# A change to a kernel

A Trainium2 kernel in raw Bass for eight cores. Each change is traced through the code before it is run; then its result is given, and at the end why.

## The inputs

From the reference program:

~~~python
D_MODEL = 1024
BATCH = 8
SEQ = 2048
DEPTH = 1
DEC_BATCH = 128
DEC_SEQ = 1
PAST_LEN = 16384
PAGE_SIZE = 128
MIX_WIDTH = D_MODEL
POOL_WINDOWS = (2, 4, 8, 16)
POOL_GROUPS = len(POOL_WINDOWS)
POOL_WIDTH = MIX_WIDTH // 2
POOL_GC = POOL_WIDTH // POOL_GROUPS
POOL_HIST = max(POOL_WINDOWS) - 1
CONV_WIDTH = MIX_WIDTH - POOL_WIDTH
CONV_HEADS = 8
CONV_K = 3
IN_COLS = POOL_WIDTH + 3 * CONV_WIDTH
D_FF = 2816
PLE_DIM = 256
EPS = 1e-6
kernel_name = "hybrid_pool_shortconv_convffn_step"
def setup_inputs(seed: int = 0) -> dict:
    key = jax.random.key(seed)
    ks = iter(jax.random.split(key, 32))
    f32 = jnp.float32
    nrm = lambda shape, s=1.0: (jax.random.normal(next(ks), shape, f32) * s)
    gain = lambda shape: 1.0 + 0.05 * jax.random.normal(next(ks), shape, f32)
    return {
        "x_prompt": nrm((BATCH, SEQ, D_MODEL)),
        "x_sample": nrm((DEC_BATCH, DEC_SEQ, D_MODEL)),
        "state_pool": nrm((DEPTH, DEC_BATCH, POOL_HIST, POOL_WIDTH)),
        "state_conv": nrm((DEPTH, DEC_BATCH, CONV_K - 1, CONV_WIDTH)),
        "state_ffn": nrm((DEPTH, DEC_BATCH, CONV_K - 1, 2 * D_FF)),
        "p_prompt": nrm((DEPTH, BATCH, SEQ, PLE_DIM)),
        "p_sample": nrm((DEPTH, DEC_BATCH, DEC_SEQ, PLE_DIM)),
        "g_mix": gain((DEPTH, D_MODEL)),
        "w_in": nrm((DEPTH, D_MODEL, IN_COLS), D_MODEL ** -0.5),
        "w_pool": nrm((DEPTH, POOL_GROUPS, POOL_GC, POOL_GC), POOL_GC ** -0.5),
        "pool_scale": gain((DEPTH, POOL_WIDTH)),
        "conv_w": nrm((DEPTH, CONV_K, CONV_WIDTH), CONV_K ** -0.5),
        "conv_b": nrm((DEPTH, CONV_WIDTH), 0.02),
        "w_out": nrm((DEPTH, MIX_WIDTH, D_MODEL), MIX_WIDTH ** -0.5),
        "g_ffn": gain((DEPTH, D_MODEL)),
        "w_up": nrm((DEPTH, D_MODEL, 2 * D_FF), D_MODEL ** -0.5),
        "ffn_conv_w": nrm((DEPTH, CONV_K, 2 * D_FF), CONV_K ** -0.5),
        "ffn_conv_b": nrm((DEPTH, 2 * D_FF), 0.02),
        "w_down": nrm((DEPTH, D_FF, D_MODEL), D_FF ** -0.5),
        "g_ple": gain((DEPTH, D_MODEL)),
        "w_ple_gate": nrm((DEPTH, D_MODEL, D_MODEL), D_MODEL ** -0.5),
        "w_ple_proj": nrm((DEPTH, PLE_DIM, D_MODEL), PLE_DIM ** -0.5),
        "g_final": gain((D_MODEL,)),
    }
~~~

## The kernel

This version passes the check below. Parts that the changes do not touch are left out, as marked.

~~~python
import numpy as np
from contextlib import ExitStack
import concourse.bass as bass
import concourse.mybir as mybir
from concourse.bass_utils import run_bass_kernel_spmd
F32 = mybir.dt.float32
F32R = mybir.dt.float32r
AF = mybir.ActivationFunctionType
ALU = mybir.AluOpType
NCORES = 8
NPROMPT = 2048
NS = 16
BW = 416
BN = (416, 416, 416, 408, 408)
BO = (0, 416, 832, 1248, 1656)
NBLK = 5
LASTB = 4
NPR_LAST = BN[LASTB] - NS
TILES = ((0, 1, 2), (3, 4))
# ... lines 20 to 26 left out
ROWW = 432
NSCR = 9
# ... lines 29 to 31 left out
NRS = 5
EPS = 1e-6
GM, GF, GP, GFIN, PSC, CW, CB, FW, FB, NV = 0, 8, 16, 24, 32, 36, 48, 52, 184, 228
# ... lines 35 to 43 left out
    def tick(self, *name):
        self.n += 1
        assert name not in self.at, name
        self.at[name] = self.n
        return 1
# ... lines 49 to 56 left out
    def wait_ge(self, sem, count):
        if self.seen.get(sem.name, 0) < count:
            self.seen[sem.name] = count
            self.e.wait_ge(sem, count)
# ... lines 61 to 72 left out
def pair_of(subs, b):
    return next(S for S in subs if b in S)
def down_groups(t):
    return ((0, 1), (2, 3), (4, 5), (6, 7)) if t == 0 else ((0, 1, 2), (3, 4), (5, 6), (7,))
PROJ_AT = ({(1, 0): (((0, 1), 0),), (1, 1): (((0, 1), 1),), (2, 0): (((2,), 0),), (2, 1): (((2,), 1),),
# ... lines 78 to 85 stand in the diff
PROJ_ORDER = (0, 1, 2, 4, 5, 6, 3, 7)
X4S = (4, 5, 6, 7)
GSQ = (0, 1, 2, 3, 6, 7, 0, 1)
FOLDED = (("mix", 3), ("mix", 4), ("fin", 2))
PLACE = (0, 1, 2, 3, 4, 5, 1, 3)
# ... lines 91 to 96 left out
X_PIECE = {0: (0, 0, 1, 1, 2, 2, 3, 3), 1: (4, 4, 4, 4, 5, 5, 8, 8), 2: (6,) * 4 + (7,) * 4, 3: (11,) * 8, 4: (10,) * 8}
def sums_len(g):
    return 2 + g
def chained(kind, b):
    return kind in ("ffn", "ple") and b not in (2, LASTB)
def norm_plan():
# ... lines 103 to 109 stand in the diff
    return out
NORMS = norm_plan()
class Homes:
    def __init__(self):
        self.bank, self.bank_before = {}, {}
        self.scr, self.scr_before = {}, {}
        self.root, self.root_before = {}, {}
# ... lines 117 to 121 left out
    def take_banks(self, n, *name):
        for i in list(self.cool):
            self.cool[i] -= n
            if self.cool[i] <= 0:
                del self.cool[i]
        p = self.next["ps"]
        for _ in range(16):
            if n == 2 and p % 2:
                p = (p + 1) % 8
            if not any((p + i) in self.held or (p + i) in self.cool for i in range(n)):
                break
            p = (p + 1) % 8
        else:
            raise AssertionError("banks")
        self.next["ps"] = (p + n) % 8
        self.bank[name] = p
        self.bank_before[name] = tuple(self.had.get(("ps", p + i)) for i in range(n))
        for i in range(n):
            self.had["ps", p + i] = name
        return p
    def hold_stat(self, *name):
        for c in (7, 6, 5, 4):
            if c not in self.held:
                self.held.add(c)
                self.bank[("st",) + name] = c
                self.bank_before[("st",) + name] = (self.had.get(("ps", c)),)
                self.had["ps", c] = ("st",) + name
                return
        raise AssertionError("stat banks")
    def rest_stat(self, *name):
        c = self.bank[("st",) + name]
        self.held.discard(c)
        self.cool[c] = 5
    def ring(self, what, n):
        s = self.next[what]
        for _ in range(n):
# ... lines 158 to 162 left out
    def take_scr(self, *name, keep=False):
        s = self.ring("scr", NSCR)
        self.scr[name] = s
        self.scr_before[name] = self.had.get(("scr", s))
        self.had["scr", s] = name
        if keep:
            self.kept["scr"].add(s)
# ... lines 170 to 172 left out
    def take_root(self, *name):
        s = self.ring("rs", NRS)
        self.root[name] = s
        self.root_before[name] = self.had.get(("rs", s))
        self.had["rs", s] = name
        self.kept["rs"].add(s)
    def give_root(self, *name):
        self.kept["rs"].discard(self.root[name])
    def walk(self):
# ... lines 182 to 189 stand in the diff
            for pi in range(3):
                for n, (j, S) in enumerate(up_order(t, pi)):
                    for q in range(2):
                        self.take_banks(len(S), "up", q, j, S)
                        if pi == 0 and n == 0 and q == 0:
                            self.rest_stat("ffn", TILES[t][-1])
                        self.take_scr("up", q, j, S)
# ... lines 197 to 214 left out
            for bi, b in enumerate(TILES[t]):
                self.hold_stat("ple", b)
                if t == 0 and bi == 1:
                    self.hold_stat("mix", 4)
                self.walk_proj(t, "pd", b)
            for bi, b in enumerate(TILES[t]):
                self.walk_gate(t, bi, b)
# ... lines 222 to 239 stand in the diff
                        pass
    def sums(self, S, g):
        self.take_scr("sum0", S, g, keep=True)
        self.take_scr("sum1", S, g, keep=True)
        yield
        for _ in range(g):
# ... lines 246 to 284 left out
        for _ in more:
# ... lines 286 to 288 left out
        bi = blks.index(b)
# ... lines 290 to 328 left out
def build_pass(found):
    nc = bass.Bass("TRN2", target_bir_lowering=False, dynamic_dma_scratch_size=2048)
    homes = Homes()
    PE, ACT, DVE, POOL = (Tally(found and found[i]) for i in range(4))
# ... lines 333 to 364 left out
    with es:
        def sb(name, shape, dt=F32):
            return es.enter_context(nc.sbuf_tensor(name, shape, dt))
# ... lines 368 to 370 left out
        SCR = sb("SCR", [128, NSCR, 2, ROWW])
        WS = sb("WS", [128, NW, WCOL], F32R)
        RS = sb("RS", [128, NRS, BW])
# ... lines 374 to 376 left out
        EPSV = sb("EPSV", [128, 1])
# ... lines 378 to 387 left out
        PS = es.enter_context(nc.psum_tensor("PS", [128, 8, 512], F32))
        def sem(name):
            return es.enter_context(nc.semaphore(name))
        pe_done, act_done, dve_done, pool_done = (sem(n + "_done") for n in ("pe", "act", "dve", "pool"))
        vec_landed, wp_landed, state_landed, side_out = (
            sem(n) for n in ("vec_landed", "wp_landed", "state_landed", "side_out"))
        x_landed = [sem("x_landed%d" % i) for i in range(12)]
# ... lines 395 to 398 left out
        RAW = R[:, RSLOT[3], :, :].rearrange("p k c -> p (k c)")
        U2 = RAW[:, 0:4 * ROWW].rearrange("p (g c) -> p g c", g=4)
        X4 = SCR[:, 4:8, :, :].rearrange("p s b c -> p (s b) c")
        def vcol(c):
            return VEC[:, c:c + 1]
        def r_at(b, k):
            return R[:, RSLOT[b], k, 0:BN[b]]
        def r_wide(S, k):
            return R[:, RSLOT[S[0]]:RSLOT[S[0]] + len(S), k, 0:BN[S[0]]]
        def h_at(b, k, halo=0):
            return H[:, k, HBASE[b] - halo:HBASE[b] + BN[b]]
        def g_at(b, k):
            o = GSLOT[b] * BW
            return GB[:, k, o:o + BN[b]]
# ... lines 413 to 415 left out
        def scr(i, S, a=0, z=None):
            z = BN[S[0]] if z is None else z
            return SCR[:, i, 0:len(S), 16 + a:16 + z]
        def psv(bank, S, a=0, z=None):
            z = BN[S[0]] if z is None else z
            return PS[:, bank:bank + len(S), a:z]
        def row(S, g, a, z, bi=0, nb=1):
            if S == (2,):
                return U2[:, g:g + 1, 16 + a:16 + z]
            return SCR[:, homes.scr["row", S, g], bi:bi + nb, 16 + a:16 + z]
        def sq_at(kind, b, k):
            if (kind, b) in FOLDED:
                return place_at(kind, b, PLACE[k])
            if kind == "fin":
                o = GSLOT[b] * BW
                return GB[:, GSQ[k], o:o + BN[b]]
            return h_at(b, k)
# ... lines 433 to 442 left out
        def root_at(kind, b):
            if (kind, b) in homes.root:
                return RS[:, homes.root[kind, b], 0:BN[b]]
            return PS[:, homes.bank["st", kind, b], 0:BN[b]]
        def stat_at(kind, b):
            return PS[:, homes.bank["st", kind, b], 0:BN[b]]
        def terms(kind, b):
            if (kind, b) in FOLDED:
                return [("sum", add) for add in last_adds(kind, b)]
            pairs = NORMS[kind, b][0]
# ... lines 453 to 460 left out
        def pe_program(e):
            w = Lane(e)
            ones_taken = {}
            def unit(t, u):
                i = t * NUNIT + u
                w.wait_ge(w_landed[i % NW], 16 * (i // NW + 1))
                return i
# ... lines 468 to 479 left out
            def side_by_side(groups, b, nk, rhs, ready, halo=0, order=None, after=None, late=0):
                order = order or tuple(range(nk))
                early, half = groups[:len(groups) - late], nk // 2
                steps = [(i, early) for i in range(half)] + [(i, groups[-late:]) for i in range(half if late else 0)]
                for i, now in steps + [(i, groups) for i in range(half, nk)]:
                    k = order[i]
                    for name, S, u in now:
                        lhs = w_at(u, nk)
                        for bi, c in enumerate(S):
                            if i == 0:
                                bank_free(name, bi)
                            ready(c, k)
                            ins = e.matmul(PS[:, homes.bank[name] + bi, 0:BN[c] + halo], lhs[:, k, :], rhs(c, k),
                                           start=i == 0, stop=i == nk - 1)
                        if i == nk - 1:
                            ins.then_inc(pe_done, PE.tick(*name))
                            PE.also("unit", u)
                    if after and i in after:
                        after[i]()
            def group(name, S, u, nk, rhs, ready, halo=0, mid=None):
                lhs = w_at(u, nk)
                for bi, c in enumerate(S):
                    bank_free(name, bi)
                    for k in range(nk):
                        ready(c, k)
                        ins = e.matmul(PS[:, homes.bank[name] + bi, 0:BN[c] + halo], lhs[:, k, :], rhs(c, k),
                                       start=k == 0, stop=k == nk - 1)
                        if bi == len(S) - 1 and k == nk - 1:
                            ins.then_inc(pe_done, PE.tick(*name))
                            PE.also("unit", u)
                    if bi == 0 and mid:
                        mid()
            def ones(kind, b, n=8):
                todo = terms(kind, b)
                i = ones_taken.get((kind, b), 0)
                for what, m in todo[i:i + n]:
# ... lines 516 to 528 left out
                    else:
                        w.wait_ge(act_done, ACT("sq", kind, b, m))
                    rhs = place_at(kind, b, m[0]) if what == "sum" else sq_at(kind, b, 2 * m if what == "pair" else m)
                    e.matmul(stat_at(kind, b), ONES[:, :], rhs, start=i == 0,
                             stop=i == len(todo) - 1).then_inc(pe_done, PE.tick("one", kind, b, i))
                    i += 1
                    if i == len(todo):
                        PE.also("stat", kind, b)
                ones_taken[kind, b] = i
            def h_rhs(halo):
                return lambda c, k: h_at(c, k, halo)
            def h_ready(kind, halo=None):
                def ready(c, k):
                    if halo and c in (0, 3):
# ... lines 543 to 560 stand in the diff
                for bi, c in enumerate(S):
                    bank_free(name, bi)
                    w.wait_ge(dve_done, DVE("sum_end", S, g))
# ... lines 564 to 570 stand in the diff
                        group(("cg", j, S), S, unit(t, u), 8, h_rhs(2), ready, halo=2)
                        group(("hv", j, S), S, unit(t, u + 1), 8, h_rhs(2), ready, halo=2)
                        for S_, g in PROJ_AT[t].get((j, si), ()):
                            pool_projection(S_, g)
                        group(("bg", j, S), S, unit(t, u + 2), 8, h_rhs(0), ready)
            def closing(t, b):
                def ready_sums():
                    ones("ffn", b)
# ... lines 579 to 581 left out
            def out_stage(t):
                def ready(c, k):
# ... lines 584 to 598 left out
            def up_stage(t, pi):
                ready = h_ready("ffn", (None, "hsf")[t])
# ... lines 601 to 606 left out
            def g_ready(t, pi):
                def ready(c, k):
# ... lines 609 to 611 left out
            def down_stage(t, pi):
                ready = g_ready(t, pi)
                nk = PARTS[pi][1] - PARTS[pi][0]
                for gi, ocs in enumerate(down_groups(t)):
                    for S in SUBS[t]:
                        if gi == 0:
                            side_by_side([(("dn", pi, oc, S), S, unit(t, DN0[pi] + oc)) for oc in ocs], S, nk, g_at,
                                         ready, late=(0, 1)[t])
# ... lines 620 to 624 left out
            def last_down_stage(t):
                ready = g_ready(t, 2)
                blks = TILES[t]
                for bi, b in enumerate(blks):
                    side_by_side([(("pd", b, oc), (b,), unit(t, DN0[2] + oc)) for oc in range(4)], b, 8, g_at, ready,
                                 after={3: lambda: ones("ple", blks[bi - 1])} if bi else None)
# ... lines 631 to 635 left out
            def gate_stage(t):
                ready = h_ready("ple")
                blks = TILES[t]
                for bi, b in enumerate(blks):
                    for oc in range(8):
# ... lines 641 to 650 left out
                        w.wait_ge(act_done, ACT("half", b))
                        for k in range(2):
                            ins = e.matmul(PS[:, homes.bank["gp", b, oc], 0:BN[b]], wp[:, k, c0:c0 + 128],
                                           g_at(b, 4 + k), start=k == 0, stop=k == 1)
                        ins.then_inc(pe_done, PE.tick("gp", b, oc))
                        PE.also("unit", i)
                        if b not in (2, LASTB) and oc in (5, 7):
                            ones("fin", b, 1)
                        elif b == LASTB and oc >= 3:
                            ones("fin", b, 2 if oc == 7 else 1)
                        if bi and oc == (2, 1)[t]:
# ... lines 662 to 668 stand in the diff
                    up_stage(t, pi)
                    if pi < 2:
                        down_stage(t, pi)
                last_down_stage(t)
                gate_stage(t)
            ones("fin", LASTB)
        def act_program(e):
            w = Lane(e)
            def scr_free(*name):
                old = homes.scr_before[name]
                if old is None:
# ... lines 680 to 685 stand in the diff
                    w.wait_ge(dve_done, DVE("tap", *old[1:]))
                    if LASTB in old[2]:
                        w.wait_ge(pool_done, POOL("cout", old[1]))
                elif old[0] == "cv":
                    w.wait_ge(dve_done, DVE("bg", *old[1:]))
                elif old[0] == "up":
                    w.wait_ge(pool_done, POOL("g", *old[2:]))
                elif old[0] == "gt":
                    w.wait_ge(pool_done, POOL("r", *old[1:]))
                elif old[0] == "x4":
                    w.wait_ge(dve_done, DVE("ap", "mix", 4, 2 * (old[1] - 4) + 1))
            def square(kind, b, k):
                if k in NORMS[kind, b][1]:
                    return
                if kind == "mix":
                    w.wait_ge(x_landed[X_PIECE[b][k]], 16)
                elif kind == "ffn":
                    w.wait_ge(dve_done, DVE("po", b, k))
                elif kind == "ple":
                    w.wait_ge(dve_done, DVE("pd", b, k))
                elif (b, k) == (LASTB, 7):
                    w.wait_ge(dve_done, DVE("r", b, k))
                else:
                    w.wait_ge(pool_done, POOL("r", b, k))
                if k >= 6 and (kind, b) in FOLDED:
                    if kind == "fin":
                        w.wait_ge(dve_done, DVE("pair", kind, b, k - 6))
                    else:
                        w.wait_ge(pool_done, POOL("add", kind, b, *DVE_ADDS[k - 6]))
                elif k >= 6 and kind == "fin":
                    if b != LASTB and k == 7:
                        w.wait_ge(dve_done, DVE("pair", kind, b, 0))
                    else:
                        w.wait_ge(pe_done, PE("one", kind, b, k - 6))
                e.activation(out=sq_at(kind, b, k), in_=norm_in(kind, b, k),
                             func=AF.Square).then_inc(act_done, ACT.tick("sq", kind, b, k))
            def close(kind, b, func=AF.Ln):
                w.wait_ge(pe_done, PE("stat", kind, b))
                e.activation(out=root_at(kind, b), in_=stat_at(kind, b), func=func, bias=EPSV[:, 0:1],
                             scale=1.0 / 1024.0).then_inc(act_done, ACT.tick("close", kind, b))
                if func == AF.Ln:
                    root(kind, b)
            def close_copied(kind, b):
                w.wait_ge(act_done, ACT("close", kind, b))
                e.activation(out=root_at(kind, b), in_=root_at(kind, b),
                             func=AF.Ln).then_inc(act_done, ACT.tick("log", kind, b))
                w.wait_ge(act_done, ACT("log", kind, b))
                root(kind, b)
            def root(kind, b):
                w.wait_ge(act_done, ACT("close", kind, b))
                e.activation(out=root_at(kind, b), in_=root_at(kind, b), func=AF.Exp,
                             scale=-0.5).then_inc(act_done, ACT.tick("root", kind, b))
# ... lines 738 to 766 stand in the diff
            def pool_projection(S, g):
                w.wait_ge(pe_done, PE("pm", S, g))
                w.wait_ge(vec_landed, 16)
                e.activation(out=g_wide(S, g), in_=psv(homes.bank["pm", S, g], S), func=AF.Identity,
                             scale=vcol(PSC + g)).then_inc(act_done, ACT.tick("pm", S, g))
            def conv_stage(t):
                for j in range(4):
                    for si, S in enumerate(conv_subs(t, j)):
# ... lines 775 to 777 left out
                        w.wait_ge(pe_done, PE("cg", j, S))
                        e.activation(out=scr(CG, S, -2), in_=psv(homes.bank["cg", j, S], S, 0, n + 2),
                                     func=AF.Copy).then_inc(act_done, ACT.tick("cg", j, S))
# ... lines 781 to 783 left out
                        e.activation(out=scr(CV, S), in_=scr(CG, S), func=AF.Identity, scale=vcol(CW + 8 + j),
                                     bias=vcol(CB + j)).then_inc(act_done, ACT.tick("cv", j, S))
# ... lines 786 to 798 left out
            def up_stage(t, pi):
                if pi == 0:
                    close("ffn", TILES[t][-1])
                for j, S in up_order(t, pi):
                    n = BN[S[0]]
                    for q in range(2):
                        c = j + 22 * q
                        bk, A = homes.bank["up", q, j, S], homes.scr["up", q, j, S]
# ... lines 807 to 811 left out
                        e.activation(out=scr(A, S), in_=psv(bk, S, 2, n + 2), func=AF.Identity,
                                     scale=vcol(FW + 88 + c),
                                     bias=vcol(FB + c)).then_inc(act_done, ACT.tick("up", q, j, S))
                    A = homes.scr["up", 0, j, S]
# ... lines 816 to 835 left out
            def gate_stage(t):
                blks = TILES[t]
                for bi, b in enumerate(blks):
                    for oc in range(8):
# ... lines 840 to 845 left out
                        e.activation(out=scr(homes.scr["gt", b, oc], (b,)), in_=psv(homes.bank["gt", b, oc], (b,)),
                                     func=AF.Tanh, scale=0.5).then_inc(act_done, ACT.tick("gt", b, oc))
# ... lines 848 to 853 left out
                        if bi and oc == 0:
                            square("fin", blks[bi - 1], 7)
                        if bi and t == 0 and oc == 2:
                            close("fin", blks[bi - 1], AF.Identity)
                        if bi and t == 1 and oc == 1:
                            close("fin", blks[bi - 1])
# ... lines 860 to 870 stand in the diff
                    up_stage(t, pi)
                    if t == 0 and pi == 1:
                        for k in range(8):
                            square("mix", 3, k)
                        close("mix", 3)
                last_down_stage(t)
                gate_stage(t)
            close("fin", LASTB)
        def dve_program(e):
            w = Lane(e)
            def scr_free(*name):
                old = homes.scr_before[name]
                if old is None:
# ... lines 884 to 889 stand in the diff
                    w.wait_ge(dve_done, DVE("tap", *old[1:]))
                    if LASTB in old[2]:
                        w.wait_ge(pool_done, POOL("cout", old[1]))
                elif old[0] == "cv":
                    w.wait_ge(dve_done, DVE("bg", *old[1:]))
                elif old[0] == "up":
                    w.wait_ge(pool_done, POOL("g", *old[2:]))
                elif old[0] == "gt":
                    w.wait_ge(pool_done, POOL("r", *old[1:]))
                elif old[0] == "x4":
                    w.wait_ge(dve_done, DVE("ap", "mix", 4, 2 * (old[1] - 4) + 1))
            def square(kind, b, k):
                w.wait_ge(x_landed[X_PIECE[b][k]], 16)
                x = norm_in(kind, b, k)
                e.tensor_tensor(out=sq_at(kind, b, k), in0=x, in1=x,
                                op=ALU.mult).then_inc(dve_done, DVE.tick("sq", kind, b, k))
            def apply(kind, b, k):
                w.wait_ge(vec_landed, 16)
                w.wait_ge(act_done, ACT("root", kind, b))
                if kind == "mix" and b > 2:
                    w.wait_ge(pe_done, PE("gt", b - 3, 7))
                gain = {"mix": GM, "ffn": GF, "ple": GP, "fin": GFIN}[kind]
                e.scalar_tensor_tensor(out=r_at(b, k) if kind == "fin" else h_at(b, k), in0=norm_in(kind, b, k),
                                       scalar=vcol(gain + k), in1=root_at(kind, b), op0=ALU.mult,
                                       op1=ALU.mult).then_inc(dve_done, DVE.tick("ap", kind, b, k))
            def applies(kind, b, ks):
                for k in ks:
                    apply(kind, b, k)
            def pool_sums(S, g):
# ... lines 919 to 925 stand in the diff
                                op=ALU.add).then_inc(dve_done, DVE.tick("sum", S, g, 0))
                yield
                for i in range(g):
                    sh, lo = 2 << i, 4 << i
# ... lines 930 to 932 left out
                    e.tensor_tensor(out=SCR[:, dst, 0:nb, lo:16 + n], in0=SCR[:, cur, 0:nb, lo:16 + n],
                                    in1=SCR[:, cur, 0:nb, lo - sh:16 + n - sh],
                                    op=ALU.add).then_inc(dve_done, DVE.tick("sum", S, g, i + 1))
# ... lines 936 to 942 left out
                if S[0] == 0:
                    w.wait_ge(pool_done, POOL("invc", g))
                    e.tensor_tensor(out=SCR[:, dst, 0, 0:15], in0=SCR[:, cur, 0, 16:31], in1=INVC[:, g, 0:15],
                                    op=ALU.mult).then_inc(dve_done, DVE.tick("head", g))
# ... lines 947 to 949 left out
                if LASTB in S:
                    us = row(S, g, NPR_LAST, n, S.index(LASTB))[:, 0, :]
                    w.wait_ge(dve_done, DVE("pools", g))
                    e.tensor_tensor(out=SCR[:, dst, 0, 0:NS], in0=us, in1=POOLS[:, g, :],
                                    op=ALU.add).then_inc(dve_done, DVE.tick("sample", g))
                    w.wait_ge(dve_done, DVE("sample", g))
                    e.scalar_tensor_tensor(out=g_at(LASTB, g)[:, NPR_LAST:n], in0=SCR[:, dst, 0, 0:NS], scalar=1.0 / wdw,
                                           in1=us, op0=ALU.mult,
# ... lines 958 to 970 stand in the diff
                                pass
            def beside_conv(t):
                if t == 1:
                    for k in range(8):
                        apply("fin", 0, k)
                        yield
                    yield
# ... lines 978 to 987 stand in the diff
                        next(beside, None)
                for j in range(4):
                    for S in conv_subs(t, j):
                        n = BN[S[0]]
                        nf = FILL_LAST if t == 1 and j == 3 else FILL[t]
                        CG, CV = homes.scr["cg", j, S], homes.scr["cv", j, S]
                        w.wait_ge(act_done, ACT("cg", j, S))
                        w.wait_ge(pe_done, PE("hv", j, S))
                        e.tensor_tensor(out=scr(CG, S, -2), in0=psv(homes.bank["hv", j, S], S, 0, n + 2),
                                        in1=scr(CG, S, -2), op=ALU.mult).then_inc(dve_done, DVE.tick("hv", j, S))
                        some(nf[0])
                        w.wait_ge(act_done, ACT("cv", j, S))
# ... lines 1000 to 1038 left out
            def up_stage(t, pi):
                for i, (j, S) in enumerate(up_order(t, pi)):
                    n = BN[S[0]]
                    first = pi == 0 and i == 0
                    for q in range(2):
                        c = j + 22 * q
                        bk, A = homes.bank["up", q, j, S], homes.scr["up", q, j, S]
# ... lines 1046 to 1065 left out
            def state_bases():
                def bc(c, n):
                    return VEC[:, c:c + n].unsqueeze(2).to_broadcast([128, n, NS])
                s0 = RAW[:, 544:1248].rearrange("p (c s) -> p c s", s=NS)
# ... lines 1070 to 1096 left out
            def down_stage(t, pi):
                for gi, ocs in enumerate(down_groups(t)):
                    for S in SUBS[t]:
                        for oc in ocs:
# ... lines 1101 to 1103 left out
                            bk = homes.bank["dn", pi, oc, S]
# ... lines 1105 to 1110 left out
            def gate_stage(t):
                blks = TILES[t]
                for bi, b in enumerate(blks):
# ... lines 1114 to 1128 left out
                    for oc in range(8):
# ... lines 1130 to 1137 left out
                        if (b, oc) == (LASTB, 7):
                            w.wait_ge(dve_done, DVE("gp", b, oc))
                            e.tensor_tensor(out=r_at(b, oc), in0=SCR[:, T, 0, 16:16 + BN[b]], in1=r_at(b, oc),
                                            op=ALU.add).then_inc(dve_done, DVE.tick("r", b, oc))
                        if b != LASTB and oc in (3, 5, 7):
                            m = oc // 2 - 1
                            w.wait_ge(act_done, ACT("sq", "fin", b, 2 * m + 1))
                            e.tensor_tensor(out=sq_at("fin", b, 2 * m), in0=sq_at("fin", b, 2 * m),
                                            in1=sq_at("fin", b, 2 * m + 1),
                                            op=ALU.add).then_inc(dve_done, DVE.tick("pair", "fin", b, m))
                        if oc in ends:
# ... lines 1149 to 1159 stand in the diff
                    up_stage(t, pi)
                    if pi < 2:
                        down_stage(t, pi)
                proj_stage(t, "pd", "ple")
                gate_stage(t)
            applies("fin", LASTB, range(8))
        def pool_program(e):
            w = Lane(e)
            sent = [0]
            def weights(n):
                for _ in range(n):
                    i = sent[0]
                    if i == NUNIT * len(TILES):
                        return
                    if i >= NW:
                        w.wait_ge(pe_done, PE("unit", i - NW))
                    u, slot = i % NUNIT, i % NW
                    cols = unit_cols[u] * 128
                    e.dma_start(out=WS[:, slot, 0:cols], in_=wst_d[u, :, 0:cols]).then_inc(w_landed[slot], 16)
                    sent[0] += 1
# ... lines 1180 to 1190 left out
            def conv_stage(t):
# ... lines 1192 to 1194 left out
                def some(n):
                    for _ in range(n):
                        if skip[0]:
                            skip[0] -= 1
                            continue
                        g = next(sums, None)
                        if g is None:
                            return
                        left[g] -= 1
                        if left[g] == 0:
                            S = (LASTB,)
                            w.wait_ge(act_done, ACT("u", LASTB, g))
                            e.tensor_copy(out=UOUT[:, g, :], in_=row(S, g, NPR_LAST - 15, BN[LASTB])[:, 0, :]
                                          ).then_inc(pool_done, POOL.tick("uout", g))
# ... lines 1209 to 1248 left out
            def up_stage(t, pi):
                order = up_order(t, pi)
                for i, (j, S) in enumerate(order):
                    A, V = homes.scr["up", 0, j, S], homes.scr["up", 1, j, S]
# ... lines 1253 to 1258 left out
                    if t == 0 and pi == 0 and i == 5:
                        w.wait_ge(dve_done, DVE("ap", "ffn", 2, 7))
                        e.tensor_copy(out=HSF[:, :, :], in_=H[:, :, 848 + BW - 2:848 + BW].bitcast(F32)
                                      ).then_inc(pool_done, POOL.tick("hsf_kept"))
            def gate_stage(t):
                blks = TILES[t]
                for bi, b in enumerate(blks):
                    for oc in range(8):
                        if (b, oc) != (LASTB, 7):
                            w.wait_ge(dve_done, DVE("gp", b, oc))
                            e.tensor_tensor(out=r_at(b, oc), in0=SCR[:, homes.scr["gt", b, oc], 0, 16:16 + BN[b]],
                                            in1=r_at(b, oc), op=ALU.add).then_inc(pool_done, POOL.tick("r", b, oc))
                        if t == 0 and bi == 1 and oc == 0:
                            w.wait_ge(pe_done, PE("gt", 0, 7))
                            w.wait_ge(pool_done, POOL("hsm_kept"))
# ... lines 1274 to 1293 stand in the diff
                    w.wait_ge(dve_done, DVE("ap", "mix", 2, 7))
                    e.tensor_copy(out=HSM[:, :, :], in_=H[:, :, 848 + BW - 16:848 + BW].bitcast(F32)
                                  ).then_inc(pool_done, POOL.tick("hsm_kept"))
                conv_stage(t)
                if t == 1:
                    w.wait_ge(pool_done, POOL("hsf_kept"))
                    w.wait_ge(pe_done, PE("bg", 3, (4,)))
                    e.tensor_copy(out=H[:, :, HBASE[3] - 2:HBASE[3]], in_=HSF[:, :, :]
                                  ).then_inc(pool_done, POOL.tick("hsf"))
# ... lines 1303 to 1312 left out
        def sp_program(e):
# ... lines 1314 to 1334 left out
            for s in X4S:
                _, q, j, S = homes.scr_before["x4", s]
# ... lines 1337 to 1360 left out
        with nc.Block() as block:
            @block.tensor
            def _(e):
                pe_program(e)
            @block.scalar
            def _(e):
                act_program(e)
            @block.vector
            def _(e):
                dve_program(e)
            @block.gpsimd
            def _(e):
                pool_program(e)
            @block.sync
            def _(e):
# ... lines 1376 to 1482 left out
~~~

## The check

Each version is built for the chip and then run in the instruction-level simulator with its race detector on. The run must end, and the outputs must be finite and agree with the reference within bounds. A version can fail by a data race, a semaphore race, a deadlock, NaN or inf, wrong values, a read of memory that it has not written, or a refusal by the build. The simulator fills memory that was never written with NaN and refuses most reads of bytes that still belong to an earlier tile.

## Change 1, to the kernel above

~~~diff
--- before.py
+++ after.py
@@ -78,8 +78,8 @@
             (3, 0): (((0, 1), 2),), (3, 1): (((0, 1), 3),)},
            {(0, 0): (((3,), 0), ((3,), 1)), (1, 0): (((3,), 2),), (2, 0): (((3,), 3),)})
 PROJ_LEFT = ((((2,), 2), ((2,), 3)), tuple(((4,), g) for g in range(4)))
-SUMS_FIRST = (((0, 1), 0), ((0, 1), 1))
-SUMS = ((((2,), 0), ((0, 1), 2), ((2,), 1), ((0, 1), 3), ((2,), 2), ((2,), 3)),
+SUMS_FIRST = (((0, 1), 0),)
+SUMS = ((((0, 1), 1), ((2,), 0), ((0, 1), 2), ((2,), 1), ((0, 1), 3), ((2,), 2), ((2,), 3)),
         tuple(((4,), g) for g in range(4)))
 FILL = {0: (1, 0, 2), 1: (2, 0, 5)}
 FILL_LAST = (1, 0, 1)
@@ -103,7 +103,7 @@
     out = {}
     for b in range(NBLK):
         last = b in (2, 4)
-        out["mix", b] = (0, {0: (1, 3, 5, 7), 1: (5, 7)}.get(b, ()))
+        out["mix", b] = (4 if b in (1, 2) else 0, (1, 3, 5, 7) if b == 0 else ())
         out["ffn", b] = (3, ())
         out["ple", b] = (2 if last else 3, ())
         out["fin", b] = (0 if b == LASTB else 3, ())
@@ -182,8 +182,14 @@
         self.hold_stat("mix", 0)
         self.rest_stat("mix", 0)
         for t in range(2):
-            self.walk_u(t)
+            if t == 0:
+                self.walk_u_weighed()
+            else:
+                self.walk_u(t)
             self.walk_conv(t)
+            if t == 0:
+                for b in TILES[0]:
+                    self.give_root("rows", b)
             for b in TILES[t]:
                 self.hold_stat("ffn", b)
                 self.walk_proj(t, "po", b)
@@ -222,18 +228,23 @@
             if t == 0:
                 self.kept["scr"].difference_update(X4S)
                 self.give_root("mix", 4)
+    def walk_u_weighed(self):
+        for g in range(4):
+            self.take_scr("row", (0, 1), g, keep=True)
+        for b in TILES[0]:
+            if b:
+                self.hold_stat("mix", b)
+            for g in range(4):
+                self.take_banks(1, "u", b, g)
+            self.take_root("rows", b)
+        self.rest_stat("mix", 1)
+        self.rest_stat("mix", 2)
     def walk_u(self, t):
         for bi, b in enumerate(TILES[t]):
-            if t == 0 and bi == 0 or t == 1:
-                S = (0, 1) if t == 0 else (b,)
-                for g in range(4):
-                    self.take_scr("row", S, g, keep=True)
-            if t == 0 and b < 2:
-                self.hold_stat("mix", b + 1)
+            for g in range(4):
+                self.take_scr("row", (b,), g, keep=True)
             for g in range(4):
                 self.take_banks(1, "u", b, g)
-            if t == 0 and b < 2:
-                self.rest_stat("mix", b + 1)
             if b == 3:
                 for g in range(4):
                     for _ in self.sums((3,), g):
@@ -543,18 +554,28 @@
                         w.wait_ge(pool_done, POOL(halo))
                     w.wait_ge(dve_done, DVE("ap", kind, c, k))
                 return ready
+            def weighed_ready(c, k):
+                if c == 0 and k in (4, 6):
+                    w.wait_ge(act_done, ACT("weighed", c, k))
+                else:
+                    w.wait_ge(dve_done, DVE("weighed", c, k))
+            def u_weighed_stage():
+                us = [unit(0, 0)]
+                for g in range(4):
+                    if g:
+                        us.append(unit(0, g))
+                    group(("u", 0, g), (0,), us[g], 8, g_at, weighed_ready)
+                side_by_side([(("u", 1, g), (1,), us[g]) for g in range(4)], 1, 8, g_at, weighed_ready)
+                side_by_side([(("u", 2, g), (2,), us[g]) for g in (0, 1)], 2, 8, g_at, weighed_ready,
+                             after={3: lambda: ones("mix", 1)})
+                side_by_side([(("u", 2, g), (2,), us[g]) for g in (2, 3)], 2, 8, g_at, weighed_ready,
+                             after={7: lambda: ones("mix", 2)})
             def u_stage(t):
-                ready = h_ready("mix", ("halo", "hsm")[t])
+                ready = h_ready("mix", "hsm")
                 for b in TILES[t]:
-                    def some(gs, after=None):
+                    for gs in ((0, 1), (2, 3)):
                         us = [unit(t, g) for g in gs]
-                        side_by_side([(("u", b, g), (b,), u) for g, u in zip(gs, us)], b, 8, h_rhs(16), ready,
-                                     halo=16, after=after)
-                    if b == 1:
-                        some(range(4), {3: lambda: ones("mix", 2, 4), 4: lambda: ones("mix", 2, 4)})
-                    else:
-                        some((0, 1))
-                        some((2, 3), {3: lambda: ones("mix", 1, 4), 7: lambda: ones("mix", 1, 4)} if b == 0 else None)
+                        side_by_side([(("u", b, g), (b,), u) for g, u in zip(gs, us)], b, 8, h_rhs(16), ready, halo=16)
             def pool_projection(S, g):
                 name = ("pm", S, g)
                 w.wait_ge(wp_landed, 16)
@@ -564,7 +585,7 @@
                     ins = e.matmul(PS[:, homes.bank[name] + bi, 0:BN[c]], WP[:, g, :], g_at(c, g), start=True, stop=True)
                 ins.then_inc(pe_done, PE.tick(*name))
             def conv_stage(t):
-                ready = h_ready("mix")
+                ready = h_ready("mix", ("halo", None)[t])
                 for j in range(4):
                     for si, S in enumerate(conv_subs(t, j)):
                         u = 4 + 3 * j
@@ -662,7 +683,10 @@
                             ones("fin", blks[bi - 1])
             ones("mix", 0)
             for t in range(2):
-                u_stage(t)
+                if t == 0:
+                    u_weighed_stage()
+                else:
+                    u_stage(t)
                 conv_stage(t)
                 out_stage(t)
                 for pi in range(3):
@@ -680,6 +704,8 @@
                     return
                 if old[0] in ("row", "sum0", "sum1"):
                     w.wait_ge(dve_done, DVE("sum_end", *old[1:]))
+                    if old[0] == "row" and old[1] == (0, 1):
+                        w.wait_ge(pool_done, POOL("history", 2))
                     if old[0] == "row" and LASTB in old[1]:
                         w.wait_ge(pool_done, POOL("uout", old[2]))
                 elif old[0] == "cg":
@@ -738,29 +764,48 @@
             def load_ln(col):
                 e.activation(out=DUMMY[:, col:col + 1], in_=EPSV[:, 0:1],
                              func=AF.Ln).then_inc(act_done, ACT.tick("table", ACT.n))
-            def rows(t, b, gs):
-                S, bi = ((0, 1), b) if b < 2 else ((b,), 0)
+            def rows(b, gs):
+                S, bi, halo = ((0, 1), b, 0) if b < 2 else ((b,), 0, 0 if b == 2 else 16)
                 for g in gs:
                     w.wait_ge(pe_done, PE("u", b, g))
-                    if bi == 0 and b != 2:
+                    if b > 2:
                         scr_free("row", S, g)
                     bk = homes.bank["u", b, g]
-                    e.activation(out=row(S, g, -16, BN[b], bi), in_=PS[:, bk:bk + 1, 0:16 + BN[b]],
+                    e.activation(out=row(S, g, -halo, BN[b], bi), in_=PS[:, bk:bk + 1, 0:halo + BN[b]],
                                  func=AF.Copy).then_inc(act_done, ACT.tick("u", b, g))
+            def weighed(b, ks):
+                w.wait_ge(vec_landed, 16)
+                for k in ks:
+                    w.wait_ge(x_landed[X_PIECE[b][k]], 16)
+                    e.activation(out=g_at(b, k), in_=r_at(b, k), func=AF.Identity,
+                                 scale=vcol(GM + k)).then_inc(act_done, ACT.tick("weighed", b, k))
+            def squares(b, ks):
+                for k in ks:
+                    square("mix", b, k)
+            def close_twice(b):
+                w.wait_ge(pe_done, PE("stat", "mix", b))
+                e.activation(out=root_at("rows", b), in_=stat_at("mix", b), func=AF.Ln, bias=EPSV[:, 0:1],
+                             scale=1.0 / 1024.0).then_inc(act_done, ACT.tick("close", "mix", b))
+                w.wait_ge(act_done, ACT("close", "mix", b))
+                for name, out in (("mix", stat_at("mix", b)), ("rows", root_at("rows", b))):
+                    e.activation(out=out, in_=root_at("rows", b), func=AF.Exp,
+                                 scale=-0.5).then_inc(act_done, ACT.tick("root", name, b))
+            def u_weighed_stage():
+                squares(0, (0, 2, 4, 6))
+                weighed(0, (4, 6))
+                close_twice(0)
+                rows(0, range(4))
+                squares(1, range(8))
+                squares(2, range(4))
+                close_twice(1)
+                rows(1, range(4))
+                squares(2, range(4, 8))
+                rows(2, (0, 1))
+                close_twice(2)
+                rows(2, (2, 3))
             def u_stage(t):
                 for b in TILES[t]:
-                    if b == 1:
-                        for k in range(8):
-                            square("mix", 2, k)
-                        close("mix", 2)
-                        rows(t, b, range(4))
-                        continue
-                    rows(t, b, (0, 1))
-                    if b == 0:
-                        for k in range(8):
-                            square("mix", 1, k)
-                        close("mix", 1)
-                    rows(t, b, (2, 3))
+                    rows(b, range(4))
                     if b == 3:
                         close_copied("fin", 0)
                         close_copied("fin", 1)
@@ -860,11 +905,10 @@
                 square("fin", blks[-1], 7)
             w.wait_ge(dve_done, DVE("eps"))
             load_ln(0)
-            for k in range(8):
-                square("mix", 0, k)
-            close("mix", 0)
+            u_weighed_stage()
             for t in range(2):
-                u_stage(t)
+                if t:
+                    u_stage(t)
                 conv_stage(t)
                 out_stage(t)
                 for pi in range(3):
@@ -884,6 +928,8 @@
                     return
                 if old[0] in ("row", "sum0", "sum1"):
                     w.wait_ge(dve_done, DVE("sum_end", *old[1:]))
+                    if old[0] == "row" and old[1] == (0, 1):
+                        w.wait_ge(pool_done, POOL("history", 2))
                     if old[0] == "row" and LASTB in old[1]:
                         w.wait_ge(pool_done, POOL("uout", old[2]))
                 elif old[0] == "cg":
@@ -919,7 +965,11 @@
                 n, nb, wdw = BN[S[0]], len(S), POOL_W[g]
                 cur, dst = homes.scr["sum0", S, g], homes.scr["sum1", S, g]
                 for b in S:
-                    w.wait_ge(act_done, ACT("u", b, g))
+                    if b < 3:
+                        w.wait_ge(pool_done, POOL("row", b, g))
+                        w.wait_ge(pool_done, POOL("history", b))
+                    else:
+                        w.wait_ge(act_done, ACT("u", b, g))
                 scr_free("sum0", S, g)
                 e.tensor_tensor(out=SCR[:, cur, 0:nb, 2:16 + n], in0=row(S, g, -14, n, 0, nb),
                                 in1=row(S, g, -15, n - 1, 0, nb),
@@ -958,13 +1008,30 @@
                                            op1=ALU.subtract).then_inc(dve_done, DVE.tick("sample_mean", g))
                 DVE.also("sum_end", S, g)
                 yield
+            def weighed(b, ks):
+                w.wait_ge(vec_landed, 16)
+                for k in ks:
+                    w.wait_ge(x_landed[X_PIECE[b][k]], 16)
+                    e.tensor_scalar(out=g_at(b, k), in0=r_at(b, k), scalar1=vcol(GM + k), scalar2=None,
+                                    op0=ALU.mult).then_inc(dve_done, DVE.tick("weighed", b, k))
+            def squares(b, ks):
+                for k in ks:
+                    square("mix", b, k)
+            def u_weighed_stage():
+                squares(0, (1, 3))
+                weighed(0, (0, 1, 2, 3))
+                squares(0, (5, 7))
+                weighed(0, (5, 7))
+                applies("mix", 0, range(8))
+                weighed(1, range(8))
+                weighed(2, range(8))
+                applies("mix", 1, range(8))
+                for S, g in SUMS_FIRST:
+                    for _ in pool_sums(S, g):
+                        pass
+                applies("mix", 2, range(8))
             def u_stage(t):
                 for b in TILES[t]:
-                    if b == 0:
-                        square("mix", 1, 5)
-                        square("mix", 1, 7)
-                    if t == 0 and b < 2:
-                        applies("mix", b + 1, range(8))
                     if b == 3:
                         for g in range(4):
                             for _ in pool_sums((3,), g):
@@ -978,10 +1045,6 @@
                 for S, g in SUMS[t]:
                     yield from pool_sums(S, g)
             def conv_stage(t):
-                if t == 0:
-                    for S, g in SUMS_FIRST:
-                        for _ in pool_sums(S, g):
-                            pass
                 beside = beside_conv(t)
                 def some(n):
                     for _ in range(n):
@@ -1149,11 +1212,10 @@
                             applies(*what, ends[oc])
             e.memset(ONES[:, :].bitcast(F32), 1.0).then_inc(dve_done, DVE.tick("ones"))
             e.memset(EPSV[:, :], EPS).then_inc(dve_done, DVE.tick("eps"))
-            for k in (1, 3, 5, 7):
-                square("mix", 0, k)
-            applies("mix", 0, range(8))
+            u_weighed_stage()
             for t in range(2):
-                u_stage(t)
+                if t:
+                    u_stage(t)
                 conv_stage(t)
                 proj_stage(t, "po", "ffn")
                 for pi in range(3):
@@ -1274,20 +1336,51 @@
                             e.tensor_copy(out=H[:, :, 8:24], in_=HSM[:, :, :]).then_inc(pool_done, POOL.tick("hsm"))
                         if bi == len(blks) - 1:
                             weights((1, 1, 0, 3)[oc % 4])
+            def rows(b, gs):
+                S, bi = ((0, 1), b) if b < 2 else ((2,), 0)
+                r = homes.root["rows", b]
+                for g in gs:
+                    w.wait_ge(act_done, ACT("root", "rows", b))
+                    w.wait_ge(act_done, ACT("u", b, g))
+                    v = row(S, g, 0, BN[b], bi)
+                    e.tensor_tensor(out=v, in0=v, in1=RS[:, r:r + 1, 0:BN[b]],
+                                    op=ALU.mult).then_inc(pool_done, POOL.tick("row", b, g))
+            def pairs(b, ms):
+                for m in ms:
+                    w.wait_ge(act_done, ACT("sq", "mix", b, 2 * m + 1))
+                    e.tensor_tensor(out=sq_at("mix", b, 2 * m), in0=sq_at("mix", b, 2 * m),
+                                    in1=sq_at("mix", b, 2 * m + 1),
+                                    op=ALU.add).then_inc(pool_done, POOL.tick("pair", "mix", b, m))
+            def history(b, out, rows):
+                w.wait_ge(pool_done, POOL("row", b - 1, 3))
+                e.tensor_copy(out=out, in_=rows).then_inc(pool_done, POOL.tick("history", b))
             e.dma_start(out=VEC[:, :], in_=vec_d).then_inc(vec_landed, 16)
             w.wait_ge(x_landed[0], 16)
             weights(4)
             e.memset(H[:, :, 0:16].bitcast(F32), 0.0).then_inc(pool_done, POOL.tick("halo"))
+            s0 = homes.scr["row", (0, 1), 0]
+            assert all(homes.scr["row", (0, 1), g] == s0 + g for g in range(4))
+            e.memset(SCR[:, s0:s0 + 4, 0, 0:16], 0.0).then_inc(pool_done, POOL.tick("history", 0))
             for g, wdw in enumerate(POOL_W):
                 e.memset(INVC[:, g, :], 1.0 / wdw).then_inc(pool_done, POOL.tick("invc0", g))
                 w.wait_ge(pool_done, POOL("invc0", g))
                 for c in range(wdw - 1):
                     e.memset(INVC[:, g, c:c + 1], 1.0 / (c + 1)).then_inc(pool_done, POOL.tick("invc", g, c))
                 POOL.also("invc", g)
-            w.wait_ge(x_landed[7], 16)
-            weights(4)
+            rows(0, range(4))
+            pairs(1, range(4))
+            history(1, SCR[:, s0:s0 + 4, 1, 0:16], SCR[:, s0:s0 + 4, 0, BW:BW + 16])
+            w.wait_ge(x_landed[6], 16)
+            weights(3)
+            pairs(2, (0, 1))
+            rows(1, (0, 1))
+            pairs(2, (2, 3))
+            weights(1)
             e.dma_start(out=WP[:, :, :], in_=w_pool_d).then_inc(wp_landed, 16)
             weights(2)
+            rows(1, (2, 3))
+            history(2, U2[:, :, 0:16], SCR[:, s0:s0 + 4, 1, BW:BW + 16])
+            rows(2, range(4))
             for t in range(2):
                 weights(4)
                 if t == 0:
~~~

### Trace

1. Hunks in order.
   - `SUMS_FIRST`/`SUMS`: sum ((0,1),1) moves into the conv filler.
   - `norm_plan`: mix 1 and 2 become four pair sums, and only mix 0 keeps DVE squares.
   - Homes: `walk_u_weighed` takes four row slots, stat banks for mix 1 and 2, twelve u banks and three `RS` roots named `rows`.
   - PE: block 0-2 u matmuls read `g_at` (x·gain) with no halo. Conv waits `halo`.
   - `scr_free` on ACT and DVE: waits `history` 2.
   - ACT: `weighed`, `close_twice`, and `rows` without halo.
   - DVE: `pool_sums` waits on Pool; `weighed`; a new opening order.
   - Pool: `rows` scaling in `SCR`/`U2`, `pairs` in `H`, `history` copies, and 4+3+1+2 weights.

2. Algebra. The old u was W·(x·g·r). The new one is W·(x·g), with r multiplied per column by Pool from `RS`. `ONES` is a full square, so r is the same on every partition and the values agree.

3. Banks, taking the ring to start at 0. Stat mix 0 gets 7 and is rested. The u(0,g) tiles get 0-3. `hold_stat("mix",1)` finds 7 not held and takes it again. The u(1,g) tiles get 4, 5, 6, 0. `hold_stat("mix",2)` takes 6, whose former owner is u(1,2). The u(2,g) tiles get 1, 2, 3, 4. Former owners are recorded in `bank_before`; the body of `bank_free` is left out. The old walk also handed bank 7 from mix 0 to mix 1.

4. Does this order deadlock?
   - PE: ones(mix 0), u0, u1, u2(0,1) with ones(mix 1) after k=3, then u2(2,3) with ones(mix 2) after k=7.
   - ACT: even squares 0, weighed 4 and 6, `close_twice(0)`, rows 0, squares 1, squares 2 (0-3), `close_twice(1)`, rows 1, squares 2 (4-7), rows 2 (0,1), `close_twice(2)`, rows 2 (2,3).
   - Pool: rows 0, pairs 1, history 1, pairs 2 (0,1), rows 1 (0,1), pairs 2 (2,3), rows 1 (2,3), history 2, rows 2.
   - ones(mix 1) needs pairs 1, which need only squares 1, and bank 7, released by the mix 0 applies. DVE issues those before weighed 1.
   - u2 g3 in bank 4 needs ACT u(1,0), issued after `close_twice(1)`, whose statistic PE has already issued.
   - ones(mix 2) in bank 6 needs ACT u(1,2) and pairs 2 (2,3), which need squares 2 (4-7). ACT reaches those after rows 1.
   - DVE's early `pool_sums((0,1),0)` needs Pool row(1,0) and history 1. Neither needs the mix 2 applies. No cycle appears.

5. Can `pool_sums` overwrite `g_at` that PE still reads?
   - For ((0,1),0): row(1,0) follows ACT u(1,0), which follows PE's k=7 of u(1,0). All four k=0 reads of `g_at(1,0)` were issued before it. The Trainium skill's tensor engine page has matmuls complete in program order, so that increment covers them.
   - For ((2,),0): u(2,2) and u(2,3) also read `g_at(2,0)`. DVE, however, first runs `applies("mix", 2, range(8))`, which waits ACT root mix 2, then PE stat mix 2, issued by `after={7: lambda: ones("mix", 2)}` behind every u2 matmul. This closes it, and covers the later conv writes to `g_at` too.

6. History edges. `ROWW` is 432, data occupies 16..431, and the last sixteen columns are 416..431 = `BW:BW+16`. History 0 is zeroed, history 1 follows row(0,3), and history 2 follows row(1,3). Sums read from column 1 and wait both `row` and `history`. Every byte is written first. The source row slots gain the wait `POOL("history", 2)` in both `scr_free` functions.

7. `close_twice`. Ln writes `RS`; after waiting `close`, Exp writes the stat bank, then Exp rewrites `RS` in place. The second Exp reads and rewrites in place the same `RS` view that the first reads, with no wait between the two; the RAW on Ln is covered by the wait. Pool waits `root, rows`, the second tick, and DVE waits `root, mix`. `RS` slots 0-2 are released in the walk after conv. Later ACT writes there come after ACT pm, which waits PE pm, then DVE `sum_end`, then Pool row.

8. `H` squares. ACT writes sq in order, and Pool's wait on odd 2m+1 also covers the even one. PE ones read the sum; DVE apply overwrites after the root, hence after PE and Pool. The `halo` memset is now awaited by conv through `("halo", None)[t]`. At t=1 the u stage still waits `hsm` first.

9. Which semaphore does `ones` wait on for a mix pair? Lines 516 to 528 are left out and unchanged. Pool ticks `pair, mix`, while the fin pairs tick on DVE. The unseen branch must choose Pool for mix; nothing printed contradicts that.

10. Filler count. Each sum has 2+g yields. The old list was 14+4+5=23; the new one is 26. With two subs per j, `FILL` (1,0,2) gives 8×3=24. The new `sum_end` steps are (01)1 at 3, (2)0 at 5, (01)2 at 9, (2)1 at 12, (01)3 at 17, (2)2 at 21 and (2)3 at 26. Projections sit between hv and bg, so taking only the first fill as done before bg, 3·it+1 steps are available: it=3 gives 10≥3, it=4 gives 13≥5, it=5 gives 16≥12, it=6 gives 19≥9, it=7 gives 22≥17. No stall there. The last two steps need a drain. The end of DVE's conv loop is left out; a `for _ in more:` line appears among the left-out Homes lines but does not prove the drain.

11. Operand rules. Pool's new `rows`, `pairs` and `history` touch only `SCR`, `RS`, `H` and `U2`, none of them PSUM. `v` and `RS[:, r:r+1, 0:BN[b]]` both have shape [128,1,n]. DVE's `weighed` takes one [P,1] scalar, legal for that engine. `GB` is already a matmul operand with k to 7. The u widths of 416 fit a bank.

12. Weights. 4+3+1+2=10 are sent before the loop, as with 4+4+2. Units 0-3 arrive in the first four, before Pool waits on anything except x.

13. Weighing. No fault follows from printed lines. The riskiest new access is the pooled mean written over weighed x in `g_at(2,0)`, closed by the mix 2 applies waiting on a statistic behind all u2 matmuls. What remains open is the unseen pair wait in `ones` and the unseen drain of 26 steps against 24. The forecast is a pass.

Verdict before the run: it passes the check (chance of passing: 69 in 100).

### Result

The version passed the check.

## Why change 1 passed

A near version failed with a data race:

~~~text
RaceCondition: Single-core race (core 0)
WRITE(SCR) without proper synchronization with prior op READ(SCR) which is Pool instruction #66, but this WRITE is only synchronized with Pool instructions through #59.
Prior Instruction I-7712 :  PL TensorCopy out=[dt.float32@R_set:[[13312, 128], [432, 4], [1, 16]]] in=[dt.float32@SCR_set+848:[[7776, 128], [864, 4], [1, 16]]]  update:S[pool_done]++1
[cut]
~~~

From that version to this one:

~~~diff
--- before.py
+++ after.py
@@ -705,4 +705,6 @@
                 if old[0] in ("row", "sum0", "sum1"):
                     w.wait_ge(dve_done, DVE("sum_end", *old[1:]))
+                    if old[0] == "row" and old[1] == (0, 1):
+                        w.wait_ge(pool_done, POOL("history", 2))
                     if old[0] == "row" and LASTB in old[1]:
                         w.wait_ge(pool_done, POOL("uout", old[2]))
@@ -927,4 +929,6 @@
                 if old[0] in ("row", "sum0", "sum1"):
                     w.wait_ge(dve_done, DVE("sum_end", *old[1:]))
+                    if old[0] == "row" and old[1] == (0, 1):
+                        w.wait_ge(pool_done, POOL("history", 2))
                     if old[0] == "row" and LASTB in old[1]:
                         w.wait_ge(pool_done, POOL("uout", old[2]))
~~~

The easiest place to break is the reuse of the `row` slots of S = (0, 1). In this version Pool's `history(2, U2[:, :, 0:16], SCR[:, s0:s0 + 4, 1, BW:BW + 16])` reads the last sixteen columns of block 1 from all four slots at once. The old rule freed such a slot on `w.wait_ge(dve_done, DVE("sum_end", *old[1:]))` alone. For g = 0 the printed waits of that sum on Pool are `POOL("row", b, g)` and `POOL("history", b)` for blocks 0 and 1 and the earlier `POOL("invc", g)`, so `sum_end` says nothing about history 2, which Pool issues later, after `rows(1, (2, 3))`.

The near version lacks just the added pair of lines in the two `scr_free` functions. Its message names the prior read: a Pool TensorCopy from `SCR_set+848` with shape 4 by 16. Offset 848 is 432 + 416, half 1 of a slot at column `BW`, so it is history 2. The later SCR write was synchronized with Pool only through #59, while the copy is #66. The writing instruction is cut; likely it is the first reuse of the g = 0 slot.

`w.wait_ge(pool_done, POOL("history", 2))` under `old[1] == (0, 1)` orders that write after the copy. The rule comes from the code and the message: every reader of a slot on another engine must be ordered before its next writer, here by a wait.

On a chip. No chip run of this version is shown, and a pass in the simulator leaves that open.

The trace in hindsight. The forecast was right. Step 6 decided it: it noted that the source slots "gain the wait `POOL("history", 2)` in both `scr_free` functions", though without showing that `sum_end` of g = 0 leaves the copy uncovered. Step 13 called another access the riskiest, "the pooled mean written over weighed x in `g_at(2,0)`"; that one is closed by the mix 2 applies, and the near version's run shows the row slots as the place that broke.

Step 9 (the pair wait in `ones`) and the drain of 26 steps in step 10 rested on left-out lines; the pass settles both for the simulator. The bank numbers of step 3 rested on an assumed start at 0.

To carry over. When a change adds a reader on another engine to a recycled buffer, check every place that frees the buffer: the waits that the next writer has passed must imply the new read, or a wait for it (or a barrier) must be added for each engine that can write the slot next.
